# A change to a kernel

A Trainium2 kernel in raw Bass. Each change is traced through the code before it is run; then its result is given, and at the end why.

## The inputs

From the reference program:

~~~python
D_MODEL = 1024
BATCH = 1
SEQ = 256
DEPTH = 1
D_MIX = D_MODEL
GDN_HEADS = 4
GDN_DK = 128
GDN_DV = 128
MLSTM_HEADS = 4
MLSTM_DK = 128
MLSTM_DV = 128
N_DIR = 2
CONV_K = 5
CHUNK = 64
PEER_HEADS = 8
PEER_NKEYS = 128
PEER_N = PEER_NKEYS * PEER_NKEYS
PEER_DKEY = 256
PEER_TOPK = 16
PEER_BLOCK = 128
EPS = 1e-6
GDN_QK = GDN_HEADS * GDN_DK
GDN_V = GDN_HEADS * GDN_DV
ML_QK = MLSTM_HEADS * MLSTM_DK
ML_V = MLSTM_HEADS * MLSTM_DV
SPLIT_SIZES = (GDN_QK, GDN_QK, GDN_V, GDN_V, N_DIR * GDN_HEADS, N_DIR * GDN_HEADS,
               ML_QK, ML_QK, ML_V, ML_V, N_DIR * MLSTM_HEADS, N_DIR * MLSTM_HEADS)
D_IN = sum(SPLIT_SIZES)
DEPTH_2 = 2
CTX_LEN = 256
GRID_W = 64
N_MIXERS = 3
MIXER_POOL = 0
MIXER_ATTN = 1
MIXER_RET = 2
POOL_WINDOWS = (2, 4, 8, 16)
POOL_GROUP = D_MODEL // 4
ATTN_HEADS = 8
ATTN_KV_HEADS = 2
ATTN_HEAD_DIM = D_MODEL // ATTN_HEADS
ATTN_GROUP = ATTN_HEADS // ATTN_KV_HEADS
Q_BLOCK = 128
ROPE_THETA = 10000.0
RET_HEADS = 4
RET_CHUNK = 128
def setup_inputs(seed=0):
    out = dict(first_inputs(seed))
    for name, value in second_inputs(seed + 1).items():
        if name != "x":
            out[name + "_2"] = value
    return out
def setup_inputs(seed=0):
    import zlib
    import numpy as np
    out = dict(_drawn_inputs(seed))
    spreads = {}
    factors = {'gdn_norm_g': 3.17,
     'mlstm_i_bias': 5.851,
     'mlstm_norm_g': 3.609,
     'normf_g': 2.753,
     'ctx_2': 3.477,
     'ada_b_2': 3.755,
     'pool_b_2': 8.0,
     'pool_scale_2': 3.962,
     'attn_q_gain_2': 8.0,
     'attn_k_gain_2': 8.0,
     'ffn_conv_b_2': 31.143,
     'norm2_g': 3.273}
    for name, (base, spread) in spreads.items():
        noise = np.random.default_rng([zlib.crc32(name.encode()), seed]).standard_normal(out[name].shape)
        drawn = base * np.exp(spread * noise) if base else spread * noise
        out[name] = __import__('jax').numpy.asarray(drawn.astype(out[name].dtype))
    for name, factor in factors.items():
        out[name] = (out[name] * factor).astype(out[name].dtype)
    return out
~~~

## The kernel

This version passes the check below. Parts that the changes do not touch are left out, as marked.

~~~python
import numpy as np
import concourse.bass as bass
from concourse import mybir
from contextlib import ExitStack
def shape_constants():
    f = np.float32
    i = np.arange(128)
    ident = np.eye(128, dtype=f)
    lo = (i[:, None] <= i[None, :]).astype(f)
    hi = (i[:, None] >= i[None, :]).astype(f)
    one, zero = np.ones((128, 128), f), np.zeros((128, 128), f)
    mask2f = np.concatenate([lo, one, zero, lo], 1)
    mask2b = np.concatenate([hi, zero, one, hi], 1)
    swap = np.zeros((128, 128), f)
    for base in (0, 64):
        for r in range(32):
# ... lines 17 to 25 stand in the diff
            b = 1 << l
            same = (i[:, None] // (2 * b)) == (i[None, :] // (2 * b))
            first = (i // b) % 2 == 0
            m = same & first[:, None] & ~first[None, :]
            levels.append((m if d == 0 else m.T).astype(f))
    levels = np.concatenate(levels, 1)
    t = np.arange(256)
    inv = np.power(10000.0, -np.arange(0, 64, 2, dtype=np.float32) / 64).astype(f)
    row = (t // 64).astype(f)[:, None] * inv
    col = (t % 64).astype(f)[:, None] * inv
    ang = np.concatenate([row, row, col, col], 1).T
    cnt = []
    for win in (2, 4, 8, 16):
        a = np.clip(t - win // 2, 0, 256)
        b = np.clip(t + win // 2, 0, 256)
        cnt.append((1.0 / (b - a)).astype(f))
    cnt = np.broadcast_to(np.concatenate(cnt), (128, 1024))
    late = np.concatenate([np.cos(ang).astype(f), np.sin(ang).astype(f), cnt], 1)
    return (np.ascontiguousarray(base, f), np.ascontiguousarray(levels, f), np.ascontiguousarray(late, f))
VECS = {"n1": 8, "mln": 4, "gdn": 1, "qg": 1, "kg": 1, "nf": 8, "c": 8, "cc": 8, "pb": 8, "psc": 8, "nw": 32,
        "adb": 96, "cw": 264, "cb": 88, "convw": 60, "small": 32}
AT = {n: sum(list(VECS.values())[:i]) for i, n in enumerate(VECS)}
NVEC = sum(VECS.values())
def packed_vectors(x):
    def cols(v):
        return np.reshape(v, (-1, 128)).T
    small = np.concatenate([np.reshape(x[n][0], -1) for n in
                            ("gdn_dt_bias", "gdn_a_log", "mlstm_i_bias", "mlstm_f_bias")])
    convw = np.transpose(np.reshape(x["conv_w"][0], (12, 128, 5)), (1, 0, 2)).reshape(128, 60)
    parts = [cols(x["norm1_g"][0]), cols(x["mlstm_norm_g"][0]), cols(x["gdn_norm_g"][0]), cols(x["attn_q_gain_2"][0]),
             cols(x["attn_k_gain_2"][0]), cols(x["normf_g"]), cols(x["c_2"][0]), cols(x["c_ctx_2"]),
             cols(x["pool_b_2"][0]), cols(x["pool_scale_2"][0]), cols(x["norm_w_2"]), cols(x["ada_b_2"]),
             cols(x["ffn_conv_w_2"]), cols(x["ffn_conv_b_2"]), convw, np.broadcast_to(small, (128, 32))]
    return np.ascontiguousarray(np.concatenate(parts, 1))
def packed_ada(w):
    w = np.reshape(w, (2, 4, 2, 128, 3, 4, 512))
# ... lines 62 to 68 stand in the diff
    F32, U32, FR = mybir.dt.float32, mybir.dt.uint32, mybir.dt.float32r
    ALU, ACT, AX = mybir.AluOpType, mybir.ActivationFunctionType, mybir.AxisListType
# ... lines 71 to 77 stand in the diff
        "p_cu": ("p_mb", 8), "p_cd": ("p_dec", 8), "p_dn": ("p_cd", 24), "p_ckv": ("p_ms", 4), "p_hs": ("p_ckv", 3),
        "p_vt": ("p_lb", 24), "p_s": ("p_cu", 22), "p_pt": ("p_q", 8), "p_o": ("p_sc", 8), "p_y": ("p_o", 8),
        "p_hb": ("p_wo", 4), "p_hr": ("p_pl", 4), "p_mrs": ("p_crs", 3),
# ... lines 81 to 87 stand in the diff
            if name in GOES_ON:
                self[name] = self[GOES_ON[name][0]]
            else:
                self[name] = ctx.enter_context(nc.semaphore(name))
            return self[name]
    S = Signals()
    def at(name, n):
        sem = S[name]
        while name in GOES_ON:
            name, before = GOES_ON[name]
            n += before
        return sem, n
    def sb(name, n, stack=ctx, p=128):
        return stack.enter_context(nc.sbuf_tensor(name, [p, n], F32))
    def bc(ap, n, at=None):
        v = ap.unsqueeze(len(ap.shape) if at is None else at)
# ... lines 104 to 114 stand in the diff
    cl = sb("cl", 1792)
    cosT, sinT, rcnt = cl[:, 0:256], cl[:, 256:512], cl[:, 512:1536]
    g2b = cl[:, 0:1024]
    vec = sb("vec", NVEC)
    mods = [sb("mods0", 96), sb("mods1", 96)]
    wring = sb("wring", 3 * 4096)
# ... lines 121 to 126 stand in the diff
    PB = derived[:, 80:96].rearrange("p (s c) -> p s c", s=2)
    rowt = sb("rowt", 768, p=8)
    rsb = sb("rsb", 256)[:, :]
    sc32 = rsb.rearrange("p (k n) -> p k n", k=8)
    wt = sb("wt", 128)[:, :]
    cvb = [sb(f"cvb{i}", 512)[:, :].rearrange("p (i n) -> p i n", i=2) for i in range(2)]
    early = ExitStack()
    arena = sb("arena", 29760, early)
    wring3 = sb("wring3", 4096, early)
    slots = [wring[:, 4096 * i:4096 * i + 4096] for i in range(3)] + [wring3[:, :]]
    ps = [ctx.enter_context(nc.psum_tensor(f"ps{i}", [128, 512], F32))[:, :] for i in range(8)]
    bank_ada = ps[7]
    rows_ada = cvb[0].rearrange("p i n -> p (i n)")
    sc32_late = gt[:, 0:256].rearrange("p (k n) -> p k n", k=8)
    LOADS_EARLY, GROUPS_EARLY = 16, 4
    def area(at, n):
        return arena[:, at:at + n]
    def vcol(name, i=0):
        return vec[:, AT[name] + i:AT[name] + i + 1]
    def vcols(name, n, i=0):
        return vec[:, AT[name] + i:AT[name] + i + n]
    def mod(l, part, c, s):
        o = ((part * 8) + c) * 2 + s
        return mods[l][:, o:o + 1]
    def flat(ap):
        return ap.rearrange("p m n -> p (m n)")
    def heads4(buf, h):
        return buf[:, 4 * h:4 * h + 4, :]
    def quad(ap):
        return ap.rearrange("p (h n) -> p h n", h=4)
    x1 = area(0, 2048).rearrange("p (t d) -> p t d", t=2)
    hT = area(2048, 2048).rearrange("p (c n) -> p c n", c=8)
    raw = area(4096, 3120).rearrange("p (b n) -> p b n", b=12)
# ... lines 160 to 172 stand in the diff
    OTs = [OT, raw2]
    X, BV, VN, KD, S1 = ET, AM, DD, ET, ET[:, 8:16, :]
    QT, KT = qkv[:, 0:4, :], qkv[:, 4:8, :]
    PTs = [area(2048 + 512 * i, 512) for i in range(4)]
    Ym = area(6144, 1024).rearrange("p (t c) -> p t c", t=2)
    Yg = area(MARK + 6144, 1024).rearrange("p (t c) -> p t c", t=2)
    yT = area(MARK, 1024).rearrange("p (c n) -> p c n", c=4)
    yTm = area(2048, 1024).rearrange("p (c n) -> p c n", c=4)
    ysq = [PTs[2], PTs[3], area(MARK + 7168, 512), area(MARK + 7680, 512)]
    yrs = gt[:, 0:16]
    def vn(d, t):
        return VN.rearrange("p (h e) n -> p e h n", h=4)[:, 2 * d + t]
    g_at = [0]
    def gtake(n):
        g_at[0] += n
        return gt[:, g_at[0] - n:g_at[0]]
    GX = gtake(64).rearrange("p (t c) -> p t c", t=2)
    GU, GE, GL = (gtake(32).rearrange("p (t c) -> p t c", t=2) for _ in range(3))
    BETA = gtake(16).rearrange("p (t c) -> p t c", t=2)
    na = gtake(8)
    Gc, Fc, GT, CC, bt, NBE, EG, EM, dns = (gtake(16) for _ in range(9))
    sm = vcols("small", 32)
# ... lines 195 to 200 left out
    h2 = area(2048, 2048).rearrange("p (t d) -> p t d", t=2)
    sco = area(4096, 4096).rearrange("p (t g n) -> p t g n", t=2, g=16)
    ring = [area(8192 + 1024 * i, 1024) for i in range(10)] + [slots[3][:, 2048 + 1024 * i:3072 + 1024 * i] for i in range(2)]
    OWN = 8192 + 10 * 1024
    xcT = area(OWN, 2048).rearrange("p (c n) -> p c n", c=8)
    hcT = area(OWN + 2048, 2048).rearrange("p (c n) -> p c n", c=8)
    actT = area(OWN + 4096, 5632).rearrange("p (b n) -> p b n", b=22)
    pt = area(OWN + 9728, 1250)
    h2T = area(OWN, 2048).rearrange("p (c n) -> p c n", c=8)
    qryT = [area(OWN + 2048 + 512 * i, 512).rearrange("p (g n) -> p g n", g=2) for i in range(4)]
    keyT = area(OWN + 4096, 2048).rearrange("p (g n) -> p g n", g=16)
    tmpA = area(OWN + 6144, 1024)
# ... lines 213 to 249 left out
    def mem(stack, name, n):
        return stack.enter_context(nc.sbuf_tensor(name, [128, n], F32))
# ... lines 252 to 325 left out
    ready, where = {}, {}
# ... lines 327 to 365 left out
    def _(sp):
        free, count, nth = [None] * 4, [0] * 4, [0]
        def load(name, until, *parts, n=4):
            i = nth[0] % n
            nth[0] += 1
            for signal in free[i] or ():
                sp.wait_ge(*at(*signal))
            for put, src in parts:
                sp.dma_start(put(slots[i]), src).then_inc(S[f"d_w{i}"], 16)
# ... lines 375 to 377 left out
        def kcols(w, c0, n):
            return ((lambda ap: ap[:, 0:8 * n].rearrange("p (k c) -> p k c", k=8)),
                    w[:, c0:c0 + n].rearrange("(k p) c -> p k c", p=128))
        def pool_w():
            return ((lambda ap: ap[:, 0:2048].rearrange("p (g c) -> p g c", g=8)),
                    a["pool_w_2"][0].rearrange("g (k p) c -> p (g k) c", p=128))
        def up_part(i):
            return lambda ap: ap.rearrange("p (k i c) -> p k i c", k=8, i=2)[:, :, i, :]
        def up(l, g):
            w = a["ffn_w_up_2"][l]
            return ((up_part(0), w[:, 256 * g:256 * g + 256].rearrange("(k p) c -> p k c", p=128)),
                    (up_part(1), w[:, 2816 + 256 * g:3072 + 256 * g].rearrange("(k p) c -> p k c", p=128)))
        def down(l, half, f0, nf):
            w = a["ffn_w_down_2"][l]
            return ((lambda ap: ap[:, 0:512 * nf].rearrange("p (f c) -> p f c", f=nf)),
# ... lines 393 to 405 stand in the diff
            load(("ada", i), ("p_ada", i + 1), (lambda ap: ap, a["ada"][i]))
        for half in range(2):
            load(("wo", half), ("p_wo", 2 * half + 2), kcols(a["w_out"][0], 512 * half, 512))
        load(("wq", 0), ("p_q", 2), kcols(a["peer_wq"][0], 0, 512))
        nth[0] = 0
        sp.wait_ge(*at("g_lev", 28))
        sp.dma_start(g2b, a["norm2_g"][0].partition_broadcast(128)).then_inc(S["d_g2"], 16)
        sp.wait_ge(*at("p_hy", 2))
        sp.dma_start(flat(keyT), a["keys"]).then_inc(S["d_k"], 16)
        for q in range(1, 4):
            load(("wq", q), ("p_q", 2 * q + 2), kcols(a["peer_wq"][0], 512 * q, 512), n=3)
        sp.wait_ge(*at("a_sc", 8))
        sp.dma_start(xin, a["ctx_2"][0].rearrange("(t p) d -> p t d", p=128)).then_inc(S["d_xc"], 16)
        sp.wait_ge(*at("v_h2", 2))
        sp.dma_start(cl[:, 0:1536], a["c_late"]).then_inc(S["d_l"], 16)
# ... lines 421 to 428 left out
        sp.wait_ge(*at("p_v", 248))
# ... lines 430 to 446 left out
        for n, (q, t) in enumerate(((0, 0), (0, 1), (1, 0), (1, 1))):
            sp.wait_ge(*at("a_yo" if t == 0 else "v_yo", q + 1))
            sp.dma_start(out[0, 128 * t:128 * t + 128, 512 * q:512 * q + 512],
                         yo[:, t, 512 * q:512 * q + 512]).then_inc(S["d_out"], 16)
        sp.wait_ge(*at("d_out", 64))
    @block.tensor
    def _(pe):
        held, turn, ring8, kept = {}, [0], [list(range(7))], {}
        def take(name, reader, n, keep=False):
            while ring8[0][turn[0] % len(ring8[0])] in kept.values():
                turn[0] += 1
            i = ring8[0][turn[0] % len(ring8[0])]
            turn[0] += 1
            if keep:
                kept[name] = i
            if i in held:
                pe.wait_ge(*at(held[i][0], held[i][1]))
            held[i] = reader, n
            where[name] = ps[i]
            return ps[i]
        def weights(name):
            s, n, ap = ready[name]
            pe.wait_ge(s, n)
            return ap
        def mm(o, l, r, start, stop):
            return pe.matmul(o, l, r, start=start, stop=stop)
        def tr(o, i):
            n = i.shape[0]
            return pe.transpose(o, i, ident[0:n, 0:n])
        def c128(i):
            return slice(128 * i, 128 * i + 128)
        pe.wait_ge(*at("d_c", 16))
        for t in range(2):
            pe.wait_ge(*at("v_xn", t + 1))
            for q in range(2):
                b = take(("hT", t, q), "v_hT", 2 * t + q + 1)
                for j in range(4):
                    k = tr(b[:, c128(j)], xn[:, t, c128(4 * q + j)])
# ... lines 485 to 495 stand in the diff
            for g in range(2):
                b = take(("pj", 2 * n + g), "a_pj", 2 * n + g + 1)
                if n == 3:
                    for kk in range(8):
                        k = mm(b, hT[:, kk, c128(g)], w[:, kk, :], kk == 0, kk == 7)
                else:
                    for i in range(2):
                        for kk in range(8):
# ... lines 504 to 509 stand in the diff
            for t in range(2):
                o = d * 8 + t * 4
                mm(b[:, o:o + 4], tri[d], GL[:, t, 4 * d:4 * d + 4], True, True)
                o += 32
                other = d != t
                mm(b[:, o:o + 4], tri[d], GL[:, t, 8 + 4 * d:12 + 4 * d], True, not other)
                if other:
                    mm(b[:, o:o + 4], ones, GL[:, 1 - t, 8 + 4 * d:12 + 4 * d], False, True)
        for t in range(2):
            k = mm(b[:, 16 + 8 * t:24 + 8 * t], ones, GL[:, t, 0:8], True, True)
        k.then_inc(S["p_cum"], 1)
        pe.wait_ge(*at("v_cc", 1))
        b = take("crow", "v_crow", 1)
        for t in range(2):
            k = tr(b[0:8, c128(t)], CC[:, 8 * t:8 * t + 8])
        k.then_inc(S["p_crow"], 1)
        def decays(h):
# ... lines 527 to 532 left out
            for d in range(2):
                for t in range(2):
                    k = mm(b[:, c128(2 * d + t)], bc(BETA[:, t, 4 * d + h], 128), ident, True, True)
            k.then_inc(S["p_dec"], 1)
        def l2(g, n):
            pe.wait_ge(*at("a_l2s", n + 1))
            b = take(("l2", g), "a_l2", n + 1)
            for j in range(8):
                k = mm(b[:, j:j + 1], sqt[:, 4 * g + j // 2, c128(j % 2)], ones[:, 0:1], True, True)
            k.then_inc(S["p_l2"], 1)
        def l2_rows(g, n):
            pe.wait_ge(*at("v_rq", n + 1))
            for i in range(2):
                b = take(("l2b", g, i), "v_l2", 2 * n + i + 1)
                for j in range(4):
                    k = mm(b[:, c128(j)], bc(rq[:, 8 * g + 4 * i + j], 128), ident, True, True)
# ... lines 549 to 555 left out
        def conditioning(groups, vectors, done):
            for g in groups:
                for kp in range(4):
                    w = weights(("ada", 4 * g + kp)).rearrange("p (k q c) -> p k q c", k=2, q=4)
                    for kk in range(2):
                        if g > 0 and kp == kk == 0:
                            pe.wait_ge(*at("a_ad", g))
                        for q in range(4):
                            k = mm(bank_ada[32 * q:32 * q + 32, :], vectors[:, 2 * kp + kk, :], w[:, kk, q, :],
                                   kp == kk == 0, kp == 3 and kk == 1)
                        if kk == 1:
# ... lines 567 to 571 left out
                for j in range(4):
                    k = mm(b[:, 8 * j:8 * j + 8], rows_ada[:, c128(j)], pick, True, True)
# ... lines 574 to 591 left out
        for h in range(4):
            b = take(("kk", h), "v_kk", h + 1)
# ... lines 594 to 601 left out
        pe.wait_ge(*at("a_c16", 1))
# ... lines 603 to 644 left out
        def mlstm():
            for h in range(4):
# ... lines 647 to 653 left out
                for d in range(2):
                    b = take(("mb", 2 * h + d), "v_mp", 2 * h + d + 1, keep=True)
                    mm(b[:, 0:256], bc(ident[0:8, 4 * d + h], 128), (mf, mb)[d], True, True).then_inc(S["p_mb"], 1)
# ... lines 657 to 685 left out
        def out_proj(n, src, k0, done):
# ... lines 687 to 689 left out
            for kk in range(4):
                k = mm(b, src[:, kk, c128(t)], w[:, k0 + kk, :], kk == 0, kk == 3)
# ... lines 692 to 756 left out
        for t in range(2):
            pe.wait_ge(*at("v_h2", t + 1))
            for q in range(2):
                b = take(("h2T", t, q), "a_h2T", 2 * t + q + 1)
                for j in range(4):
                    k = tr(b[:, c128(j)], h2[:, t, c128(4 * q + j)])
                k.then_inc(S["p_h2T"], 1)
        def queries(h):
            w = weights(("wq", h // 2)).rearrange("p (k c) -> p k c", k=8)
            b = take(("q", h), "a_q", h + 1)
            for i in range(2):
                for kk in range(8):
                    k = mm(b[:, 256 * i:256 * i + 256], w[:, kk, c128(2 * (h % 2) + i)], h2T[:, kk, :], kk == 0, kk == 7)
# ... lines 770 to 780 left out
        pe.wait_ge(*at("a_h2T", 4))
# ... lines 782 to 785 left out
        def mod_sum(m):
            b = take(("crs", m), "a_crs", m + 1)
            pe.wait_ge(*at("a_csq", m + 1))
            for c in range(8):
                k = mm(b[:, 0:256], ones, hcT[:, c, :], c == 0, c == 7)
            k.then_inc(S["p_crs"], 1)
        def token_norms(m):
            b = [take(("mrs", m, t), "a_mrs", m + 1) for t in range(2)]
            for c in range(8):
                pe.wait_ge(*at("a_msq", 8 * m + c + 1))
                for t in range(2):
                    k = mm(b[t][:, 0:1], sqb[:, c, c128(t)], ones[:, 0:1], c == 0, c == 7)
# ... lines 798 to 800 left out
            for t in range(2):
                k = mm(b[:, c128(t)], bc(st[:, 44 + t], 128), ident, True, True)
            k.then_inc(S["p_mrb"], 1)
        def context():
# ... lines 805 to 808 left out
            for t in range(2):
                for q in range(2):
                    b = take(("xc", t, q), "a_xc", 2 * t + q + 1)
                    for j in range(4):
                        k = tr(b[:, c128(j)], xin[:, t, c128(4 * q + j)])
                    k.then_inc(S["p_xc"], 1)
# ... lines 815 to 820 left out
            for g in range(4):
                pe.wait_ge(*at("v_cpl", g + 1))
                b = take(("cpl", g), "v_cpx", g + 1)
                for j in range(2):
                    for kk in range(2):
                        k = mm(b[:, 256 * j:256 * j + 256], w[:, 2 * g + kk, c128(j)], hcT[:, 2 * g + kk, :], kk == 0, kk == 1)
# ... lines 827 to 833 left out
            for n in range(22):
# ... lines 835 to 839 left out
                for i in range(2):
                    for kk in range(8):
                        k = mm(b[:, 256 * i:256 * i + 256], wu[:, kk, i, c128(n % 2)], hcT[:, kk, :], kk == 0, kk == 7)
# ... lines 843 to 865 left out
            for hk in range(2):
                for kk in range(8):
                    k = mm(b[:, 256 * hk:256 * hk + 256], wk[:, kk, c128(hk)], hcT[:, kk, :], kk == 0, kk == 7)
            k.then_inc(S["p_ckv"], 1)
            yield
            for t in range(2):
                b = take(("cv", t), "a_ckv", t + 2)
                for kk in range(8):
                    k = mm(b[:, 0:256], hcT[:, kk, c128(t)], wk[:, kk, 256:512], kk == 0, kk == 7)
# ... lines 875 to 921 left out
        for t in range(2):
            pe.wait_ge(*at("v_xn", 3 + t))
            for q in range(2):
# ... lines 925 to 927 left out
                k.then_inc(S["p_xT"], 1)
        token_norms(0)
        w = weights("pool")[:, 0:2048].rearrange("p (g c) -> p g c", g=8)
        for n, g in enumerate((0, 2, 3, 1)):
            pe.wait_ge(*at("g_pl" if g < 2 else "v_pl", (1, 2, 1, 2)[g]))
            b = take(("pl", g), "v_px", 2 * n + 2)
            for j in range(2):
                for kk in range(2):
                    k = mm(b[:, 256 * j:256 * j + 256], w[:, 2 * g + kk, c128(j)], sqb[:, 2 * g + kk, :], kk == 0, kk == 1)
# ... lines 937 to 940 left out
        def row_there(base, c):
            pe.wait_ge(*at("g_row" if c % 2 else "v_row", base + c // 2 + 1))
# ... lines 943 to 947 left out
        def rows_first(fresh):
            return [(kk, i) for kk in range(8) for i in range(2)] if fresh else [(kk, i) for i in range(2) for kk in range(8)]
        def ffn(l, n0, m):
            hx, ax = ffx[l][0:2], ffx[l][2:4]
            token_norms(m)
            for n in range(22):
                b = both_halves(("up", l, n), "v_up", 22 * l + n + 1, n == 0)
                w = piece(n0 + n)
                for kk, i in rows_first(n == 0):
                    if n == 0 and i == 0:
                        row_there(rows_of[m], kk)
                    k = mm3(b[i], both(w, 128 * (2 * kk + i), 128), both(hx, 256 * kk, 256),
                            kk == 0, kk == 7)
# ... lines 961 to 982 left out
        for kk, hk in rows_first(True):
            if hk == 0:
                row_there(rows_of[2], kk)
            k = mm3(b[hk], both(w, 256 * kk + 128 * hk, 128), both(ahx, 256 * kk, 256), kk == 0, kk == 7)
        k.then_inc(S["p_u"], 1)
        w = piece(35)
        for t in range(2):
            b = take(("v", t), "a_vt", t + 1)
            for kk in range(8):
                k = mm3(b[:, 0:256], both(ahx, 256 * kk + 128 * t, 128), both(w, 256 * kk, 256), kk == 0, kk == 7)
            k.then_inc(S["p_vt" if t == 0 else "p_u"], 1)
        def headnorm(n, x, rope):
            pe.wait_ge(*at("a_hsq", n + 1))
            b = take(("hs", n), "a_hrs", n + 1)
            for i in range(4):
                k = mm(b[:, i:i + 1], scrs[n % 3][0][:, c128(i)], ones[:, 0:1], True, True)
# ... lines 999 to 1002 left out
            for i in range(4):
                k = mm(b[:, c128(i)], bc(st[:, 32 + 4 * (n % 3) + i], 128), ident, True, True)
# ... lines 1005 to 1008 left out
            mm(b[:, 0:256 * rope], swap, x[:, 0:256 * rope], True, True).then_inc(S["p_hr"], 1)
            yield
        hn = [headnorm(0, kTt[:, 0, :], 1), headnorm(1, kTt[:, 1, :], 1)]
        def colproj3(n0, name, reader, r0, per, base=None):
            for u in range(2):
                fresh = u == 0 and base is not None
                b = both_halves((name, u), reader, r0 + per * u, fresh)
                w = piece(n0 + u)
                for kk, i in rows_first(fresh):
                    if fresh and i == 0:
                        row_there(base, kk)
                    k = mm3(b[i], both(w, 256 * kk + 128 * i, 128), both(ahx, 256 * kk, 256), kk == 0, kk == 7)
# ... lines 1021 to 1083 left out
    @block.vector
    def _(ve):
        own = [0]
        def seq(ins):
            own[0] += 1
            ins.then_inc(S["v_own"], 1)
            ve.wait_ge(*at("v_own", own[0]))
        def told(ins, name, n):
            ins.then_inc(S[name], 1)
            ve.wait_ge(*at(name, n))
        def tt(o, x, y, op):
            return ve.tensor_tensor(o, x, y, op)
        def ts(o, x, s1, s2, op0, op1):
            return ve.tensor_scalar(o, x, s1, s2, op0, op1)
        def stt(o, x, s, y, op0, op1):
# ... lines 1099 to 1104 stand in the diff
        seq(ve.memset(mv[:, :, :, 128:129], 1.0))
        def inv_norm(t, n):
            ve.wait_ge(*at("a_ss", n))
            seq(ve.reciprocal(ss[:, 4 * t + 2:4 * t + 3], ss[:, 4 * t + 1:4 * t + 2]))
            return ss[:, 4 * t + 2:4 * t + 3]
        for t in range(2):
            r = inv_norm(t, t + 1)
            told(ts(xn[:, t, :], x1[:, t, :], r, None, MUL, BYP), "v_xn", t + 1)
        ve.wait_ge(*at("d_v", 16))
        for t in range(2):
            for q in range(2):
                ve.wait_ge(*at("p_hT", 2 * t + q + 1))
                told(tt(hT[:, 4 * q:4 * q + 4, 128 * t:128 * t + 128], quad(where["hT", t, q]),
                        bc(vcols("n1", 4, 4 * q), 128), MUL), "v_hT", 2 * t + q + 1)
        ve.wait_ge(*at("p_g", 1))
        gv = where["gv"][:, 0:64].rearrange("p (t c) -> p t c", t=2)
        seq(tt(GX[:, :, 0:8], gv[:, :, 0:8], bc(sm[:, 0:8], 2, 1), ADD))
        seq(ve.tensor_copy(GX[:, :, 8:16], gv[:, :, 8:16]))
        told(tt(GX[:, :, 16:32], gv[:, :, 16:32], bc(sm[:, 16:32], 2, 1), ADD), "v_gps", 1)
        seq(ve.tensor_copy(GU[:, :, 0:8], GX[:, :, 0:8]))
        told(ts(GU[:, :, 8:16], GX[:, :, 24:32], -1.0, None, MUL, BYP), "v_gu", 1)
        told(stt(GE, GU, -1.0, GU, MUL, MIN), "v_ge", 1)
        ve.wait_ge(*at("a_gl", 1))
        seq(stt(GL, GU, 0.0, GE, MAX, ADD))
        seq(stt(GL[:, :, 0:8], GL[:, :, 0:8], -1.0, bc(na, 2, 1), MUL, MUL))
        told(ts(GL[:, :, 8:16], GL[:, :, 8:16], -1.0, None, MUL, BYP), "v_gl", 1)
        ve.wait_ge(*at("p_cum", 1))
# ... lines 1132 to 1137 left out
        ve.wait_ge(*at("a_eg", 1))
        seq(stt(NBE, EG, -1.0, bt, MUL, MUL))
        ve.wait_ge(*at("p_crow", 1))
# ... lines 1141 to 1188 left out
        for h in range(4):
            ve.wait_ge(*at("p_kk", h + 1))
            told(tt(pairs(heads4(AM, h)), pairs(heads4(AM, h)), bc(where["kk", h][:, 0:256], 2, 1), MUL), "v_kk", h + 1)
# ... lines 1192 to 1195 left out
        for h in range(4):
            ve.wait_ge(*at("g_lev", h + 1))
            told(tt(heads4(DT, h), bc(ident, 4, 1), heads4(OT, h), SUB), "v_dt0", h + 1)
# ... lines 1199 to 1231 left out
        def mlstm():
            ve.wait_ge(*at("p_pj", 16))
            ve.wait_ge(*at("a_em", 1))
# ... lines 1235 to 1350 left out
        def topk(i, part):
# ... lines 1352 to 1373 left out
            elif part == 4:
# ... lines 1375 to 1377 left out
                seq(tt(oh.rearrange("p (q a) -> p q a", q=32), bc(ijf, 16), bc(iota16, 32, 1), ALU.is_equal))
# ... lines 1379 to 1452 left out
        def context():
# ... lines 1454 to 1457 left out
            ve.wait_ge(*at("a_xc", 4))
# ... lines 1459 to 1499 left out
        for t in range(2):
            for q in range(2):
                ve.wait_ge(*at("p_xT", 2 * t + q + 1))
                told(tt(xT[:, 4 * q:4 * q + 4, 128 * t:128 * t + 128], quad(where["xT", t, q]),
                        bc(vcols("nf", 4, 4 * q), 128), MUL), "v_xT", 2 * t + q + 1)
        def scaled(m, o, split=None):
            l, q = MODS[m]
            ve.wait_ge(*at("a_mrs", m + 1))
            told(ve.reciprocal(st[:, 44:46], st[:, 44:46]), "v_mrc", m + 1)
# ... lines 1509 to 1513 left out
        def row_lo(base, buf, src, shift=None):
            def f(c):
                ve.wait_ge(*at("a_rh", 2 * base + c + 1))
                o = slice(256 * c, 256 * c + 256)
                lo, hi = buf[1][:, o].bitcast(FR), buf[0][:, o]
                k = stt(lo, src[:, c, :], shift(c), hi, ADD, SUB) if shift else tt(lo, src[:, c, :], hi, SUB)
                told(k, "v_row", base + c // 2 + 1)
            return f
        told(ve.memset(gt[:, 0:256], 0.0), "v_zero", 2)
# ... lines 1523 to 1538 left out
        def lo_part(n, name, src, size, part=None):
            ve.wait_ge(*at("a_hi", n + 1))
            hi, lo = (like(x[:, 0:size], src) for x in whl[n % 3])
            if part is not None:
                hi, lo, src = (x[:, 4 * part:4 * part + 4, :] for x in (hi, lo, src))
            k = tt(lo.bitcast(FR), src, hi, SUB)
# ... lines 1545 to 1588 left out
        def headnorm(n, x, gain, rope):
            rs = st[:, 32 + 4 * (n % 3):36 + 4 * (n % 3)]
# ... lines 1591 to 1617 left out
        def head_max(h):
            for t in range(2):
                n = 2 * h + t
                sx = st[:, 8 * (n % 4):8 * (n % 4) + 8]
# ... lines 1622 to 1624 left out
        def head_scale(h):
            for t in range(2):
                n = 2 * h + t
                sx = st[:, 8 * (n % 4):8 * (n % 4) + 8]
# ... lines 1629 to 1674 left out
    def _(ac):
        own = [0]
        def seq(ins):
            own[0] += 1
            ins.then_inc(S["a_own"], 1)
            ac.wait_ge(*at("a_own", own[0]))
        def told(ins, name, n):
            ins.then_inc(S[name], 1)
            ac.wait_ge(*at(name, n))
        def actf(o, x, f, bias=0.0, scale=1.0, accum=None):
            return ac.activation(o, x, f, bias=bias, scale=scale, accum_out=accum)
        def copy(o, x):
            return ac.activation(o, x, ACT.Copy)
        def halves(b):
            return b.rearrange("p (i n) -> p i n", i=2)
        def rms(x, tmp, t, n):
# ... lines 1691 to 1709 stand in the diff
                b = where["pj", 2 * n + g]
                if n < 3:
                    c = (4, 8, 0)[n] + 2 * g
                    k = copy(raw[:, c:c + 2, 2:258], halves(b))
                elif n == 3:
                    k = copy(mv[:, g, :, 0:128], quad(b))
                else:
                    o = (mqT, mkT, zT, moT)[n - 4][:, 2 * g:2 * g + 2, :]
                    k = actf(o, halves(b), (ACT.Copy, ACT.Copy, ACT.Silu, ACT.Sigmoid)[n - 4])
                told(k, "a_pj", 2 * n + g + 1)
        def decays(h):
            ac.wait_ge(*at("v_sub", h + 1))
            e = flat(heads4(ET, h))
            told(actf(e, e, ACT.Exp), "a_et", h + 1)
        def conv(g, n):
            for blk in range(4 * g, 4 * g + 4):
                k = actf(qkv[:, blk, :], raw[:, blk, 0:256], ACT.Copy, scale=vcol("convw", 5 * blk))
# ... lines 1727 to 1729 left out
        def conv_out(g, n):
            ac.wait_ge(*at("v_conv", n + 1))
            q = qkv[:, 4 * g:4 * g + 4, :]
            told(actf(q, q, ACT.Silu), "a_conv", n + 1)
        def squares(g, n):
            told(actf(sqt[:, 4 * g:4 * g + 4, :], qkv[:, 4 * g:4 * g + 4, :], ACT.Square), "a_l2s", n + 1)
        def roots(g, n):
            ac.wait_ge(*at("p_l2", n + 1))
            told(actf(rq[:, 8 * g:8 * g + 8], where["l2", g][:, 0:8], ACT.Sqrt, bias=eps), "a_l2", n + 1)
        def tokens(n, dst):
            for t in range(2):
                ac.wait_ge(*at("p_tok", 2 * n + t + 1))
                told(copy(dst[:, t], quad(where["tok", 2 * n + t])), "a_tok", 2 * n + t + 1)
        evac(0)
        ac.wait_ge(*at("v_cc", 1))
        seq(actf(EG, Gc, ACT.Exp))
        told(actf(GT, GT, ACT.Exp), "a_eg", 1)
# ... lines 1747 to 1751 left out
        told(actf(EM, EM, ACT.Exp), "a_em", 1)
# ... lines 1753 to 1771 left out
        for h in range(4):
            ac.wait_ge(*at("p_dd", h + 1))
            told(copy(heads4(DD, h), quad(where["dd", h])), "a_dd", h + 1)
        def conditioning(groups):
            for g in groups:
# ... lines 1777 to 1781 left out
                told(copy(rows_ada, bank_ada), "a_ad", g + 1)
# ... lines 1783 to 1787 left out
        def level(l, h, part):
            n = 4 * (l - 1) + h + 1
            if part == 0:
# ... lines 1791 to 1793 left out
                told(copy(flat(heads4(X, h)), where["la", n]), "a_lx", n)
        def y_root(n):
            ac.wait_ge(*at("v_yrs", n + 1))
            rs = yrs[:, 4 * ((n + 2) % 4):4 * ((n + 2) % 4) + 4]
            told(actf(rs, rs, ACT.Sqrt, bias=eps, scale=1.0 / 128), "a_yrs", n + 1)
        def mlstm():
            for h in range(4):
                yield
                for d in range(2):
                    n = 2 * h + d
                    ac.wait_ge(*at("v_mp", n + 1))
                    told(actf(PTs[n % 4], PTs[n % 4], ACT.Exp), "a_mp", n + 1)
# ... lines 1806 to 1825 left out
        for d in range(2):
            ac.wait_ge(*at("p_s0", d + 1))
            told(copy(vn(d, d), quad(where["s0", d])), "a_vn", d + 1)
        for d in range(2):
            ac.wait_ge(*at("p_s1", d + 1))
            told(copy(S1.rearrange("p (h e) n -> p e h n", h=4)[:, d], quad(where["s1", d])), "a_s1", d + 1)
        for d in range(2):
            ac.wait_ge(*at("p_s3", d + 1))
            told(copy(vn(d, 1 - d), quad(where["s3", d])), "a_vn", d + 3)
        for t in range(2):
            ac.wait_ge(*at("p_go", t + 1))
            told(copy(Yg[:, t, :], where["go", t]), "a_go", t + 1)
# ... lines 1838 to 1842 left out
        for t in range(2):
            for q in range(2):
                ac.wait_ge(*at("p_h2T", 2 * t + q + 1))
                told(copy(h2T[:, 4 * q:4 * q + 4, 128 * t:128 * t + 128], quad(where["h2T", t, q])), "a_h2T", 2 * t + q + 1)
        def queries(h):
            ac.wait_ge(*at("p_q", h + 1))
            told(copy(qryT[h % 4], halves(where["q", h])), "a_q", h + 1)
            yield
            ac.wait_ge(*at("p_sc", h + 1))
            told(copy(sco[:, :, 2 * h:2 * h + 2, :], where["sc", h].rearrange("p (t i n) -> p t i n", t=2, i=2)), "a_sc", h + 1)
# ... lines 1853 to 1856 left out
        def peer():
            for what in turns():
                if what[0] == "topk" and what[2] == 3:
# ... lines 1860 to 1863 left out
                    told(actf(exs[i % 2], best, ACT.Exp, bias=nmx, accum=ssm[i % 2][:, 0:1]), "a_exs", i + 1)
                elif what[0] == "use" and ROWS[what[1]][0] == "u" and ROWS[what[1]][2] % 16 == 15:
# ... lines 1866 to 1870 left out
                    told(actf(gl, dots[j % 2], ACT.Gelu), "a_gelu", j + 1)
                yield what[0]
        def modulated_c(m, o, l, q):
            ac.wait_ge(*(at("a_xc", 4), at("v_cpx", 4), at("v_cx", 8))[m])
            told(actf(hcT, xcT, ACT.Square), "a_csq", m + 1)
            yield
            ac.wait_ge(*at("p_crs", m + 1))
            told(actf(rsb, where["crs", m][:, 0:256], ACT.Sqrt, bias=eps, scale=1.0 / 1024), "a_crs", m + 1)
            yield
            ac.wait_ge(*at("v_ad", 2 * l + q + 1))
            for c in range(8):
                ac.wait_ge(*at("v_cm", 8 * m + c + 1))
                told(actf(o(c), o(c), ACT.Identity, bias=mod(l, 3 * q, c, 1)), "a_cid", 8 * m + c + 1)
            yield
        def conv_mid(l, b, cv, blk):
            for i in range(2):
                k = actf(cv[:, i, :], b[i], ACT.Identity, bias=vcol("cb", 44 * l + blk + 22 * i),
# ... lines 1888 to 1891 left out
        def context():
# ... lines 1893 to 1895 left out
            for t in range(2):
                for q in range(2):
                    ac.wait_ge(*at("p_xc", 2 * t + q + 1))
                    told(copy(xcT[:, 4 * q:4 * q + 4, 128 * t:128 * t + 128], quad(where["xc", t, q])), "a_xc", 2 * t + q + 1)
            yield
            yield from modulated_c(0, lambda c: hpc_c[:, c, 8:264], 0, 0)
            for c in range(8):
                told(actf(xcT[:, c, :], xcT[:, c, :], ACT.Identity, bias=PB[:, 1, c:c + 1]), "a_cb", c + 1)
# ... lines 1904 to 1906 left out
            def after(blk):
# ... lines 1908 to 1913 left out
                told(actf(cv[:, 0, :], cv[:, 0, :], ACT.Silu), "a_csi", blk + 1)
# ... lines 1915 to 1923 left out
            told(copy(kc_keep, where["ck"]), "a_ckv", 1)
            yield
            for t in range(2):
                ac.wait_ge(*at("p_ckv", t + 2))
                told(copy(vc_keep[:, t, :], where["cv", t][:, 0:256]), "a_ckv", t + 2)
                yield
        woven(peer(), context())
        seq(actf(st[:, 46:47], eps, ACT.Sqrt))
# ... lines 1932 to 1934 left out
        def modulated(m, o, arrive, split=None, between=None):
            l, q = MODS[m]
            seq(actf(st[:, 46:47], eps, ACT.Sqrt))
            for c in range(8):
# ... lines 1939 to 1941 left out
                told(actf(sqb[:, c, :], xT[:, c, :], ACT.Square), "a_msq", 8 * m + c + 1)
            ac.wait_ge(*at("p_mrs", m + 1))
            for t in range(2):
                k = actf(st[:, 44 + t:45 + t], where["mrs", m, t][:, 0:1], ACT.Sqrt, bias=eps, scale=1.0 / 1024)
            told(k, "a_mrs", m + 1)
            ac.wait_ge(*at("v_ad", 2 * l + q + 1))
            for c in range(8):
# ... lines 1949 to 1952 left out
                if not split or c % 2 == 1:
                    told(actf(o(c), o(c), ACT.Identity, bias=shift), "a_mid", c + 1 if m == 0 else mids(m, c))
        def row_hi(base, buf, src):
            def f(c, shift=0.0):
                told(actf(buf[0][:, 256 * c:256 * c + 256].bitcast(FR), src[:, c, :], ACT.Identity, bias=shift),
                     "a_rh", 2 * base + c + 1)
            return f
        def hi_part(n, name, src, size):
# ... lines 1961 to 1963 left out
            told(copy(like(whl[n % 3][0][:, 0:size].bitcast(FR), src), src), "a_hi", n + 1)
# ... lines 1965 to 1967 left out
        for c in range(8):
            told(actf(xT[:, c, :], xT[:, c, :], ACT.Identity, bias=PB[:, 0, c:c + 1]), "a_mb", c + 1)
        ac.wait_ge(*at("v_zero", 2))
        told(actf(sc32_late[:, :, 0:2].rearrange("p c s -> p s c"), vcols("c", 16).rearrange("p (s c) -> p s c", s=2), ACT.Silu), "a_c2", 1)
        def ffn(l, n0, m, arrive):
# ... lines 1973 to 1975 left out
            def after(blk):
# ... lines 1977 to 1983 left out
                told(actf(cv[:, 0, :], cv[:, 0, :], ACT.Silu), "a_si", 22 * l + blk + 1)
# ... lines 1985 to 2000 left out
        seq(copy(kTt[:, :, 256:512], kc_keep.rearrange("p (c n) -> p c n", c=2)))
        seq(copy(vt[:, 2:4, :], vc_keep))
        ac.wait_ge(*at("p_u", 35))
        for hk in range(2):
            k = copy(kTt[:, hk, 0:256], where["k"][hk])
        told(k, "a_k", 1)
        ac.wait_ge(*at("p_vt", 1))
        told(copy(vt[:, 0, :], where["v", 0][:, 0:256]), "a_vt", 1)
        ac.wait_ge(*at("p_u", 36))
        told(copy(vt[:, 1, :], where["v", 1][:, 0:256]), "a_vt", 2)
        ac.wait_ge(*at("v_row", 8))
        ac.wait_ge(*at("g_row", 8))
        def square(n):
            if n > 2:
                ac.wait_ge(*at("v_hn", n - 2))
            told(actf(scrs[n % 3][0], hn_of[n][0], ACT.Square), "a_hsq", n + 1)
        def root(n):
            ac.wait_ge(*at("p_hs", n + 1))
            told(actf(st[:, 32 + 4 * (n % 3):36 + 4 * (n % 3)], where["hs", n][:, 0:4], ACT.Sqrt, bias=eps, scale=1.0 / 128),
                 "a_hrs", n + 1)
        for q in range(2):
            for u in range(2):
                hi_part(36 + 2 * q + u, *half_piece(("q", q), u))
            for u in range(2):
                ac.wait_ge(*at("p_u", 37 + 2 * q + u))
                for i in range(2):
                    k = copy(qT[:, 4 * q + 2 * u + i, :], where[("qp", q), u][i])
# ... lines 2028 to 2037 left out
        def exps(h):
            for t in range(2):
                n = 2 * h + t
                sx = st[:, 8 * (n % 4):8 * (n % 4) + 8]
# ... lines 2042 to 2044 left out
                told(actf(pr[:, 512 * (n % 4):512 * (n % 4) + 512], where["s", n], ACT.Exp, bias=sx[:, 1:2], scale=SC,
                          accum=sx[:, 2:3]), "a_p", n + 1)
        def turned(h):
# ... lines 2048 to 2051 left out
            told(copy(PTb[:, :, 0:128], quad(where["pt", 2 * h])), "a_pT", h + 1)
        def out_head(h):
            ac.wait_ge(*at("p_o", h + 1))
            told(copy(oT[:, h, :], where["o", h][:, 0:256]), "a_oT", h + 1)
# ... lines 2056 to 2077 left out
        for q in range(2):
            ac.wait_ge(*at("p_y", 2 * q + 1))
            told(copy(yo[:, 0, 512 * q:512 * q + 512], where["y", q, 0]), "a_yo", q + 1)
    @block.gpsimd
    def _(po):
        own = [0]
        def seq(ins):
            own[0] += 1
            ins.then_inc(S["g_own"], 1)
            po.wait_ge(*at("g_own", own[0]))
        def told(ins, name, n):
            ins.then_inc(S[name], 1)
            po.wait_ge(*at(name, n))
# ... lines 2091 to 2152 left out
        def row_lo(base, buf, src, m=None):
            for c in range(1, 8, 2):
                po.wait_ge(*at("a_rh", 2 * base + c + 1))
# ... lines 2156 to 2158 left out
                told(po.tensor_tensor(buf[1][:, o].bitcast(FR), src[:, c, :], buf[0][:, o], SUB), "g_row", base + c // 2 + 1)
# ... lines 2160 to 2184 left out
def kernel(**inputs):
# ... lines 2186 to 2189 left out
    base, levels, late = shape_constants()
    x = {n: np.asarray(v) for n, v in inputs.items()}
    given = {n: x[n] for n in _INS}
    given |= {"ada": packed_ada(x["ada_w_2"]), "c_base": base, "c_levels": levels, "c_late": late, "vec": packed_vectors(x),
              "gates": packed_gates(x["w_in"][0]), "keys": packed_keys(x["peer_keys"][0])}
    for name, value in given.items():
        v = np.ascontiguousarray(value)
        arrays[f"in_{name}"] = v
        args[name] = nc.dram_tensor(f"in_{name}", v.shape, mybir.dt.from_np(v.dtype), kind="ExternalInput").ap()
    out = nc.dram_tensor("out_0", (1, 256, 1024), mybir.dt.float32, kind="ExternalOutput").ap()
# ... lines 2200 to 2202 left out
~~~

## The check

Each version is built for the chip and then run in the instruction-level simulator with its race detector on. The run must end, and the outputs must be finite and agree with the reference within bounds. A version can fail by a data race, a semaphore race, a deadlock, NaN or inf, wrong values, a read of memory that it has not written, or a refusal by the build. The simulator fills memory that was never written with NaN and refuses most reads of bytes that still belong to an earlier tile.

## Change 1, to the kernel above

~~~diff
--- before.py
+++ after.py
@@ -17,9 +17,8 @@
             swap[base + 32 + r, base + r] = -1.0
             swap[base + r, base + 32 + r] = 1.0
     iota = np.broadcast_to(np.arange(16, dtype=f), (128, 16))
-    eps = np.full((128, 8), 1e-6, f)
     pick = (i[:, None] == 32 * np.repeat(np.arange(4), 2) + np.tile(np.arange(2), 4)).astype(f)
-    base = np.concatenate([ident, lo, hi, mask2f, mask2b, swap, iota, one, eps, pick], 1)
+    base = np.concatenate([ident, lo, hi, mask2f, mask2b, swap, iota, one, pick], 1)
     levels = []
     for d in range(2):
         for l in range(7):
@@ -62,7 +61,8 @@
     return np.ascontiguousarray(np.transpose(w, (0, 4, 1, 3, 2, 5, 6)).reshape(24, 128, 4096))
 def packed_gates(w):
     g = np.concatenate([w[:, 2048:2064], w[:, 4112:4128]], 1)
-    return np.ascontiguousarray(np.transpose(np.reshape(g, (8, 128, 32)), (1, 0, 2)).reshape(128, 256))
+    g = np.transpose(np.reshape(g, (8, 128, 32)), (1, 0, 2)).reshape(128, 256)
+    return np.ascontiguousarray(np.concatenate([g, np.tile(np.eye(32, dtype=np.float32), (4, 1))], 1))
 def packed_keys(k):
     return np.ascontiguousarray(np.transpose(np.reshape(k, (16, 128, 128)), (2, 0, 1)).reshape(128, 2048))
 def program(nc, a, out):
@@ -71,7 +71,7 @@
     MUL, ADD, SUB, MAX, MIN, BYP = ALU.mult, ALU.add, ALU.subtract, ALU.max, ALU.min, ALU.bypass
     ctx = ExitStack()
     GOES_ON = {
-        "p_h2T": ("p_hT", 4), "p_xc": ("p_h2T", 4), "p_xT": ("p_xc", 4), "p_cum": ("p_g", 1), "p_crow": ("p_cum", 1),
+        "p_gp": ("p_hT", 4), "p_h2T": ("p_gp", 1), "p_xc": ("p_h2T", 4), "p_xT": ("p_xc", 4), "p_cum": ("p_g", 1), "p_crow": ("p_cum", 1),
         "p_em": ("p_crow", 1), "p_ym": ("p_mo", 8), "p_s0": ("p_ym", 2), "p_s1": ("p_s0", 2), "p_s2": ("p_s1", 2), "p_qs": ("p_s2", 2),
         "p_go": ("p_s3", 2), "p_hy": ("p_go", 2), "p_wo": ("p_hy", 2), "p_wom": ("p_ada", 16), "p_adb": ("p_wom", 4), "p_kq": ("p_kk", 4), "p_dd": ("p_kq", 4),
         "p_la": ("p_dd", 4), "p_q": ("p_pj", 16), "p_sc": ("p_tok", 4), "p_cpl": ("p_l2", 2), "p_pl": ("p_cpl", 4),
@@ -81,7 +81,7 @@
         "v_gu": ("v_gps", 1), "v_ge": ("v_gu", 1), "v_gl": ("v_ge", 1), "v_cum": ("v_gl", 1), "v_cc": ("v_cum", 1),
         "v_crow": ("v_cc", 1), "v_rows": ("v_crow", 1), "v_em": ("v_rows", 1), "v_h2": ("v_em", 1), "v_xT": ("v_hT", 4),
         "v_pq": ("v_kk", 4),
-        "a_gl": ("a_c16", 1), "a_eg": ("a_gl", 1), "a_em": ("a_eg", 1), "a_h2T": ("a_em", 1), "a_xc": ("a_h2T", 4),
+        "a_gp": ("a_c16", 1), "a_gl": ("a_gp", 1), "a_eg": ("a_gl", 1), "a_em": ("a_eg", 1), "a_h2T": ("a_em", 1), "a_xc": ("a_h2T", 4),
         "a_mrs": ("a_crs", 3), "v_mrc": ("v_rq", 2), "p_mrb": ("p_l2b", 4), "a_go": ("a_vn", 4)}
     class Signals(dict):
         def __missing__(self, name):
@@ -104,11 +104,10 @@
         shape = list(v.shape)
         shape[len(ap.shape) if at is None else at] = n
         return v.broadcast_to(shape)
-    cbase = sb("cbase", 1696)
+    cbase = sb("cbase", 1688)
     ident, lo, hi = cbase[:, 0:128], cbase[:, 128:256], cbase[:, 256:384]
     mask2 = [cbase[:, 384:896], cbase[:, 896:1408]]
-    swap, iota16, ones, eps = cbase[:, 1408:1536], cbase[:, 1536:1552], cbase[:, 1552:1680], cbase[:, 1680:1681]
-    pick = cbase[:, 1688:1696]
+    swap, iota16, ones, pick = cbase[:, 1408:1536], cbase[:, 1536:1552], cbase[:, 1552:1680], cbase[:, 1680:1688]
     tri = [lo, hi]
     kc_keep = cbase[:, 384:896]
     vc_keep = cbase[:, 896:1408].rearrange("p (t e) -> p t e", t=2)
@@ -121,6 +120,7 @@
     gt = sb("gt", 340)[:, :]
     ss = sb("ss", 8)[:, :]
     st = sb("st", 48)
+    eps = st[:, 47:48]
     derived = sb("derived", 112)
     AD = derived[:, 0:64].rearrange("p (l q s c) -> p l q s c", l=2, q=2, s=2)
     PG = derived[:, 64:80].rearrange("p (s c) -> p s c", s=2)
@@ -160,13 +160,14 @@
     zT, mqT, mkT, moT = (area(7216 + 1024 * i, 1024).rearrange("p (b n) -> p b n", b=4) for i in range(4))
     mv = area(11312, 1032).rearrange("p (t h e) -> p t h e", t=2, h=4)
     qkv = area(12344, 3072).rearrange("p (b n) -> p b n", b=12)
-    wgate = area(12344, 256)
+    wgate = area(12344, 288)
     ktok = area(15416, 1024).rearrange("p (t h e) -> p t h e", t=2, h=4)
     vtok = area(16440, 1024).rearrange("p (t h e) -> p t h e", t=2, h=4)
     MARK = 17464
     ET, AM, PQ, OT, DD, DT = (area(MARK + 2048 * i, 2048).rearrange("p (m n) -> p m n", m=16) for i in range(6))
     xn = area(MARK, 2048).rearrange("p (t d) -> p t d", t=2)
     tmp1 = area(MARK + 2048, 1024)
+    gsum = tmp1[:, 0:256]
     sqt = flat(OT).rearrange("p (b n) -> p b n", b=8)
     rq = flat(DD)[:, 0:16]
     raw2 = area(4096, 2048).rearrange("p (m n) -> p m n", m=16)
@@ -393,13 +394,15 @@
                     w[128 * f0:128 * (f0 + nf), 512 * half:512 * half + 512].rearrange("(f p) c -> p f c", p=128))
         xv = a["x"][0].rearrange("(t p) d -> p t d", p=128)
         sp.dma_start(x1[:, 0, :], xv[:, 0, :]).then_inc(S["d_x0"], 16)
+        sp.dma_start(ident, a["c_base"][:, 0:128]).then_inc(S["d_c"], 16)
         sp.dma_start(x1[:, 1, :], xv[:, 1, :]).then_inc(S["d_x1"], 16)
-        sp.dma_start(cbase[:, :], a["c_base"]).then_inc(S["d_c"], 16)
         sp.dma_start(vec[:, :], a["vec"]).then_inc(S["d_v"], 16)
         sp.dma_start(wgate, a["gates"]).then_inc(S["d_g"], 16)
         w_in = a["w_in"][0]
         for n, c0 in enumerate((512, 1024, 0, 3088, 2064, 2576, 1536, 3600)):
             load(("in", n), ("p_pj", 2 * n + 2), kcols(w_in, c0, 512))
+            if n == 0:
+                sp.dma_start(cbase[:, 128:1688], a["c_base"][:, 128:1688]).then_inc(S["d_c"], 16)
             if n == 2:
                 sp.dma_start(cl[:, :], a["c_levels"]).then_inc(S["d_l"], 16)
         for i in range(LOADS_EARLY):
@@ -485,11 +488,16 @@
                 k.then_inc(S["p_hT"], 1)
         pe.wait_ge(*at("d_g", 16))
         pe.wait_ge(*at("v_hT", 4))
-        wg = wgate.rearrange("p (k c) -> p k c", k=8)
+        wg, sums = wgate[:, 0:256].rearrange("p (k c) -> p k c", k=8), wgate[:, 256:288]
+        b = take("gp", "a_gp", 1)
+        for kk in range(8):
+            q = kk % 4
+            k = mm(b[32 * q:32 * q + 32, 0:256], wg[:, kk, :], hT[:, kk, :], kk < 4, kk > 3)
+        k.then_inc(S["p_gp"], 1)
+        pe.wait_ge(*at("a_gp", 1))
         b = take("gv", "v_gps", 1)
         for t in range(2):
-            for kk in range(8):
-                k = mm(b[:, 32 * t:32 * t + 32], hT[:, kk, c128(t)], wg[:, kk, :], kk == 0, kk == 7)
+            k = mm(b[:, 32 * t:32 * t + 32], gsum[:, c128(t)], sums, True, True)
         k.then_inc(S["p_g"], 1)
         def proj(n):
             w = weights(("in", n)).rearrange("p (k c) -> p k c", k=8)
@@ -504,6 +512,7 @@
                             k = mm(b[:, 256 * i:256 * i + 256], w[:, kk, c128(2 * g + i)], hT[:, kk, :], kk == 0, kk == 7)
                 k.then_inc(S["p_pj"], 1)
         proj(0)
+        pe.wait_ge(*at("d_c", 32))
         pe.wait_ge(*at("v_gl", 1))
         b = take("cum", "v_cum", 1)
         for d in range(2):
@@ -1099,6 +1108,7 @@
             return ve.scalar_tensor_tensor(o, x, s, y, op0, op1)
         def halves(b):
             return b.rearrange("p (i n) -> p i n", i=2)
+        seq(ve.memset(eps, 1e-6))
         told(ve.memset(rsb, 0.0), "v_zero", 1)
         seq(ve.memset(raw[:, :, 0:2], 0.0))
         seq(ve.memset(raw[:, :, 258:260], 0.0))
@@ -1691,19 +1701,22 @@
             s = ss[:, 4 * t:4 * t + 4]
             seq(actf(tmp, x, ACT.Square, accum=s[:, 0:1]))
             told(actf(s[:, 1:2], s[:, 0:1], ACT.Sqrt, bias=eps, scale=1.0 / 1024), "a_ss", n)
-        ac.wait_ge(*at("d_c", 16))
+        ac.wait_ge(*at("v_zero", 1))
+        seq(actf(st[:, 46:47], eps, ACT.Sqrt))
         for t in range(2):
             ac.wait_ge(*at(f"d_x{t}", 16))
             rms(x1[:, t, :], tmp1, t, t + 1)
         ac.wait_ge(*at("d_v", 16))
-        ac.wait_ge(*at("v_zero", 1))
         told(actf(sc32[:, :, 0:2].rearrange("p c s -> p s c"), vcols("c", 16).rearrange("p (s c) -> p s c", s=2), ACT.Silu), "a_c16", 1)
+        seq(actf(na, sm[:, 8:16], ACT.Exp))
+        ac.wait_ge(*at("p_gp", 1))
+        told(copy(gsum, where["gp"][:, 0:256]), "a_gp", 1)
+        ac.wait_ge(*at("d_c", 32))
         ac.wait_ge(*at("v_gu", 1))
         seq(actf(BETA, GX[:, :, 8:16], ACT.Sigmoid))
         ac.wait_ge(*at("v_ge", 1))
         seq(actf(GE, GE, ACT.Exp))
-        seq(actf(GE, GE, ACT.Ln, bias=ones[:, 0:1]))
-        told(actf(na, sm[:, 8:16], ACT.Exp), "a_gl", 1)
+        told(actf(GE, GE, ACT.Ln, bias=ones[:, 0:1]), "a_gl", 1)
         def evac(n):
             for g in range(2):
                 ac.wait_ge(*at("p_pj", 2 * n + g + 1))
~~~

### Trace

1. Hunks in order.
- Constants: eps columns dropped; `c_base` is 1688 wide.
- `packed_gates`: 32 columns of `eye(32)` tiled four times; shape [128, 288].
- `GOES_ON`: `p_gp` follows `p_hT` at 4, `p_h2T` follows `p_gp` at 1; `a_gp` follows `a_c16`, `a_gl` follows `a_gp`.
- `cbase` 1688, `pick` at 1680:1688.
- `eps = st[:, 47:48]`.
- `wgate` 288 wide; `gsum = tmp1[:, 0:256]`.
- SP: the constant load becomes two DMAs, both on `d_c`.
- PE: new bank "gp" over four quadrants, `p_gp`, wait `a_gp`, one matmul per `t` into "gv".
- PE: new wait `d_c` 32 before the cumsum.
- DVE: memset of `eps`.
- ACT: `d_c` 16 wait replaced by `v_zero` 1; warm-up Sqrt; `na` moved; copy into `gsum`; wait `d_c` 32; `a_gl` moves to the Ln.

2. Shapes. `base` = 128·3 + 512·2 + 128 + 16 + 128 + 8 = 1688, matching `cbase` and the slices. `wgate` spans 12344..12632 inside `qkv`, whose first writer `conv` follows ACT's `a_gp` copy and `evac(0)`'s wait on `p_pj`, which PE raises after the "gv" matmuls. SBUF shrinks by 8 columns.

3. The semaphore `d_c`. Increments:
- A: `sp.dma_start(ident, a["c_base"][:, 0:128]).then_inc(S["d_c"], 16)`
- B: `sp.dma_start(cbase[:, 128:1688], a["c_base"][:, 128:1688]).then_inc(S["d_c"], 16)`

The first wait is PE's unchanged `pe.wait_ge(*at("d_c", 16))`, guarding `tr(...)` reading `ident`. No printed `GOES_ON` entry names `d_c`, so the offset is 0. Before the change one DMA carried the semaphore and 16 had a single meaning. Question: does anything make A complete before B is issued?

4. SP between A and B. It issues the `x1[:, 1, :]`, `vec` and `wgate` DMAs without waits, then `load(("in", 0), ...)`. There `i = 0` and `free[0]` is `None`, so `for signal in free[i] or ():` runs zero trips. Lines 375 to 377 of `load` are left out; the printed lines hold no other wait. B follows directly under `if n == 0:`. SP's first printed wait comes at the fifth load, when slot 0 is reused and the `p_pj` signal is awaited, which is after B. So A and B are both in flight on `d_c`.

5. What can meet the wait at 16. The Trainium skill, "DMA: Bandwidth & Descriptors", states that each SDMA engine used posts its own +1, and that when two DMAs in flight share a semaphore the later one's early completions can fill the count before the earlier has landed. Both transfers span 128 partitions, so k = 16 and each posts sixteen +1s. The same page says completion is not FIFO per issuing engine in general, while a semaphore write lands after earlier writes of its own engine. That per-engine order does not close the case: engines 0–7 can post A and B, giving 8 + 8 = 16, while engines 8–15 have posted nothing and partitions 64–127 of `ident` are absent. The transposes read `ident[0:128, 0:128]`. Is there another order for PE? Its next wait, `v_xn` at 1, derives from `d_x0` and `a_ss`; neither of these follows `d_c` now that ACT's `d_c` 16 wait is gone. The wait at 16 can be met by different increments, and it is PE's first instruction.

6. Waits at 32. `pe.wait_ge(*at("d_c", 32))` and `ac.wait_ge(*at("d_c", 32))` need all 32 increments, which means both DMAs landed. PE's covers `tri`, `ones` and later `pick`; `proj(0)` ahead of it reads neither. ACT's covers `bias=ones[:, 0:1]`. DVE's later users of `mask2` and `iota16` follow `p_cum` or `a_gl`. GpSimd's lines 2091 to 2152 are left out. These waits have one meaning.

7. `eps`. DVE: `seq(ve.memset(eps, 1e-6))` waits on its own completion, then `told(ve.memset(rsb, 0.0), "v_zero", 1)`. ACT opens with `ac.wait_ge(*at("v_zero", 1))`, so the Sqrt into `st[:, 46:47]` and `rms` read a written value. Is column 47 overwritten later? Printed `st` uses: `8 * (n % 4)` gives 0..32, `32 + 4 * (n % 3)` gives 32..44, then 44:46 and 46:47. Column 47 stays free in the printed lines. The `sc32` Silu remains behind `v_zero` 1 through the earlier wait.

8. Bank "gp". The hT transposes take banks 0..3, "gp" takes bank 4, "gv" bank 5; neither was held. Loop: kk=0 writes partitions 0:32 with start; kk=3 writes 96:128 with start; kk=4 writes 0:32, accumulating, stop; kk=7 writes 96:128, stop. `wg[:, kk, :]` is [128, 32], `hT[:, kk, :]` is [128, 256], output [32, 256]. Do the four open groups clear one another's bits? The Trainium skill, "PSUM — Partial Sum Buffer", gives the zero region as bank × written quadrants and calls groups in different quadrants independent; different column tiles may share a bank. All operands start at SBUF partition 0, a single row tile. Quadrant q ends with chunks q and q+4.

9. The second stage. `gsum[:, c128(t)]` is [128, 128] with row 32q+c holding gate c; `sums[32q+c, c'] = δ(c, c')`. The output [128 tokens, 32] sums the four quadrants, all eight chunks, in the layout `gv` expects. The two writes to bank 5 are single start-and-stop matmuls on columns 0:32 and 32:64; clearing bits leaves the data.

10. `gsum` aliasing. `tmp1` is written by `rms`'s Square under `seq`, complete before the copy on ACT. PE reads it after `a_gp`. It overlaps `AM` (MARK+2048), whose printed user waits on `p_kk`, after the "gv" matmuls; the first writer of `AM` is left out.

11. Counts. `p_hT` reaches 4, `p_gp` makes 5, `p_h2T` n maps to 5+n, and the later chain shifts with it. On ACT's chain: `a_c16` 1, `a_gp` 2, `a_gl` 3, in program order. Cycle check: PE waits `a_gp`, ACT waits `p_gp`, raised earlier by PE after `v_hT` 4 and `d_g`; ACT's prior waits are `v_zero`, `d_x*`, `d_v`. No cycle forms. `na` reads `sm` after `d_v` 16 and completes under `seq` before `a_gl`, which DVE awaits.

12. Weighing. Shapes, accumulation, `eps` and chain counts hold. The one fault is step 5: two unordered DMAs raise `d_c`, and PE waits at the intermediate 16. The ambiguity stands in the program on every schedule, ahead of the transposes' read of `ident`, so a data race on `ident` would only be its consequence. The forecast is a semaphore race on `d_c`.

Verdict before the run: it fails with a semaphore race (chance of passing: 14 in 100).

### Result

The version failed with a semaphore race.

~~~text
SemaphoreRace: PE (I-304) waits for semaphore $101 d_c >= 16, which can be met by SP (I-53) (incremented it to 16) and also by SP (I-58) (incremented it to 32): on hardware the wait may pass after either.
~~~

## Trying a fix

Step 5 found it: I-53 is the `ident` DMA, I-58 the `cbase[:, 128:1688]` DMA, and PE's I-304 is its first `d_c` 16 wait. The second DMA must be issued after the first lands; an SP wait does this without another semaphore.

~~~diff
--- before.py
+++ after.py
@@ -403,4 +403,5 @@
             load(("in", n), ("p_pj", 2 * n + 2), kcols(w_in, c0, 512))
             if n == 0:
+                sp.wait_ge(*at("d_c", 16))
                 sp.dma_start(cbase[:, 128:1688], a["c_base"][:, 128:1688]).then_inc(S["d_c"], 16)
             if n == 2:
~~~

The second DMA's increments now follow all 16 of the first, so the count of 16 means `ident` has landed, and 32 still means both. The new wait depends on a DMA that SP issued earlier, so it closes no cycle, and no count or space changes. What remains is a fault that the first one hid: a reader of constants or of `gsum`'s bytes in left-out lines, or the shifted bank rotation. A pass is likely. Chance of passing: 82 in 100.

The patched version passed the check.

The run confirms that the SP wait removes the race and that no second fault shows in the simulator; the patched version was not run on a chip. It cures the fault: the second DMA's increments come after the sixteen that PE counts. "Must be issued after" is too strong: a first wait by PE at 32, the full total, would serve too. Given up is the overlap of the `ident` DMA with the second DMA and SP's later loads.

## Why change 1 failed

The rule comes from the Trainium skill, "DMA: Bandwidth & Descriptors": only the full count shows that the data landed, and two DMAs in flight on one semaphore can fill it together. Before the change a single printed DMA raised `d_c`, so 16 was its full count. On a chip the first transposes (t = 0) could read stale bytes of `ident`; how often that happens before `v_xn` arrives was not run.

The trace in hindsight. Steps 4 and 5 decided it, and both hold. Step 4 rested on the left-out lines of `load`; the message bears out that no order there makes the wait at 16 safe.

Step 6 rested on left-out lines for `mask2` and GpSimd, step 7 on printed `st` uses alone, and step 10 on the unseen first writer of `AM`. The patched version keeps `eps`, `gsum` and the four-quadrant bank "gp" unchanged and passes, which settles those doubts for the simulator only. Step 6's waits at 32 stand unchanged as well.

To carry over. When one DMA is split in two and both parts keep the same semaphore, check every existing wait on it. A wait below the full total of the DMAs that can be in flight together does not show which one landed.
